# A change to a kernel

A Trainium2 kernel in raw Bass for eight cores. Each change is traced through the code before it is run; then its result is given, and at the end why.

## The inputs

From the reference program:

~~~python
D_MODEL = 2048
BATCH = 4
SEQ = 2048
DEPTH = 1
PLE_DIM = 256
EPS = 1e-6
NEG = -1e30
POOL_WIDTH = D_MODEL // 2
POOL_WINDOWS = (2, 4, 8, 16)
POOL_GROUPS = len(POOL_WINDOWS)
POOL_GROUP_DIM = POOL_WIDTH // POOL_GROUPS
HEAD_DIM = 128
N_HEADS = (D_MODEL // 2) // HEAD_DIM
N_KV_GROUPS = 2
HEADS_PER_GROUP = N_HEADS // N_KV_GROUPS
NSA_WIDTH = N_HEADS * HEAD_DIM
KV_WIDTH = N_KV_GROUPS * HEAD_DIM
N_BRANCH = 3
IN_WIDTH = POOL_WIDTH + NSA_WIDTH + 6 * KV_WIDTH + N_HEADS * N_BRANCH
ATTN_SCALE = HEAD_DIM ** -0.5
CMP_BLOCK = 32
CMP_STRIDE = 16
CMP_HIDDEN = 128
SEL_BLOCK = 64
N_SELECT = 16
SEL_QCHUNK = 32
WINDOW = 512
WIN_QBLOCK = 128
ROPE_THETA = 500000.0
ROPE_DIM = HEAD_DIM // 4
D_FF = -(-8 * D_MODEL // (3 * 256)) * 256
kernel_name = "hymba_pool_nsa_swiglu_ple"
def setup_inputs(seed: int = 0) -> dict:
    key = jax.random.key(seed)
    ks = jax.random.split(key, 24)
    f32 = jnp.float32
    L = DEPTH
    def nrm(k, shape, scale):
        return jax.random.normal(k, shape, f32) * scale
    def gain(k, shape):
        return 1.0 + 0.02 * jax.random.normal(k, shape, f32)
    return {
        'x': jax.random.normal(ks[0], (BATCH, SEQ, D_MODEL), f32),
        'p': jax.random.normal(ks[1], (DEPTH, BATCH, SEQ, PLE_DIM), f32),
        'in_norm_g': gain(ks[2], (L, D_MODEL)),
        'w_in': nrm(ks[3], (L, D_MODEL, IN_WIDTH), D_MODEL ** -0.5),
        'pool_w': nrm(ks[4], (L, POOL_GROUPS, POOL_GROUP_DIM, POOL_GROUP_DIM), POOL_GROUP_DIM ** -0.5),
        'pool_scale': gain(ks[5], (L, POOL_WIDTH)),
        'cmp_k_pe': nrm(ks[6], (L, CMP_BLOCK, HEAD_DIM), 0.02),
        'cmp_k_w1': nrm(ks[7], (L, CMP_BLOCK * HEAD_DIM, CMP_HIDDEN), (CMP_BLOCK * HEAD_DIM) ** -0.5),
        'cmp_k_w2': nrm(ks[8], (L, CMP_HIDDEN, HEAD_DIM), CMP_HIDDEN ** -0.5),
        'cmp_v_pe': nrm(ks[9], (L, CMP_BLOCK, HEAD_DIM), 0.02),
        'cmp_v_w1': nrm(ks[10], (L, CMP_BLOCK * HEAD_DIM, CMP_HIDDEN), (CMP_BLOCK * HEAD_DIM) ** -0.5),
        'cmp_v_w2': nrm(ks[11], (L, CMP_HIDDEN, HEAD_DIM), CMP_HIDDEN ** -0.5),
        'w_out': nrm(ks[12], (L, D_MODEL, D_MODEL), D_MODEL ** -0.5),
        'ffn_norm_g': gain(ks[13], (L, D_MODEL)),
        'w_gate': nrm(ks[14], (L, D_MODEL, D_FF), D_MODEL ** -0.5),
        'w_up': nrm(ks[15], (L, D_MODEL, D_FF), D_MODEL ** -0.5),
        'w_down': nrm(ks[16], (L, D_FF, D_MODEL), D_FF ** -0.5),
        'ple_norm_g': gain(ks[17], (L, D_MODEL)),
        'w_ple_gate': nrm(ks[18], (L, D_MODEL, D_MODEL), D_MODEL ** -0.5),
        'w_ple_proj': nrm(ks[19], (L, PLE_DIM, D_MODEL), PLE_DIM ** -0.5),
        'final_norm_g': gain(ks[20], (D_MODEL,)),
    }
~~~

## The kernel

This version passes the check below. Parts that the changes do not touch are left out, as marked.

~~~python
import numpy as np
from contextlib import ExitStack
import concourse.bass as bass
import concourse.mybir as mybir
from concourse.bass_utils import run_bass_kernel_spmd
F32 = mybir.dt.float32
BF16 = mybir.dt.bfloat16
AF = mybir.ActivationFunctionType
ALU = mybir.AluOpType
BIG = 1.0e30
SCALE = 128.0 ** -0.5
ARENA_BYTES = 212000
X_ORDER = [0, 1, 4, 6, 12, 2, 3, 5, 7, 13, 14, 15, 8, 9, 10, 11]
NQ_FF = [(0, 12), (12, 22), (22, 34), (34, 44)]
class Signal:
    def __init__(self, sem, counts, counted):
        self.sem = sem
        self.counts = counts
        self.counted = counted
        self.n = 0
    def up(self, point):
        self.n += 1
        self.counts[point] = self.n
        return self.sem, 1
    def landed(self, point):
        self.n += 16
        self.counts[point] = self.n
        return self.sem, 16
    def at(self, point):
        return self.sem, self.counts[point] if self.counted else 1
class Arena:
    def __init__(self, nc, nbytes):
        self.nbytes = nbytes
        self.t = nc.alloc_sbuf_tensor("arena", [128, nbytes // 4], F32)
# ... lines 35 to 51 left out
    def __init__(self, arena, start, end, name=""):
        self.a = arena
        self.p = start
        self.end = end
        self.name = name
    def take(self, shape, dtype=F32, parts=128):
        n = int(np.prod(shape)) * (2 if dtype == BF16 else 4)
        n = (n + 31) // 32 * 32
        off = self.p
        self.p += n
        assert self.p <= self.end, ("carver overflow", self.name, self.p, self.end)
        return self.a.view(off, shape, dtype, parts)
def plan_projection():
    plan = []
# ... lines 66 to 69 left out
    def bank(group, b=None):
        if b is None:
            b = turn[0] % 5
            turn[0] += 1
        before = tenant.get(b)
        tenant[b] = group
        return b, before
    def outer(kind, lts, banks, dcs):
        plan.append(("mm", kind, tuple(lts), tuple(banks), tuple(dcs)))
    def ev_a(kind, lt, b):
        sl = None
        if kind != 1:
            sl = stages[0] % 2
            stages[0] += 1
        plan.append(("eva", kind, lt, b, sl, stages[0] - 1))
        return sl, stages[0] - 1
    def ev_b(kind, lt, sl, nth):
        if kind != 1:
            plan.append(("evb", kind, lt, sl, nth))
    def step(new=None):
        done = None
        if begun:
            kind, lt, b = begun.pop(0)
            done = (kind, lt) + ev_a(kind, lt, b)
        if moved:
            ev_b(*moved.pop(0))
        if done is not None:
            moved.append(done)
        if new is not None:
            begun.append(new)
    def proj(kind, lt, extra=()):
        b, before = bank((kind, lt))
        outer(kind, (lt,), ((b, before),), range(16))
        step((kind, lt, b))
        plan.extend(extra)
    t4 = (0, 1, 2, 3)
    b0 = [bank((0, lt), lt) for lt in t4]
# ... lines 107 to 127 left out
    def prep(ch, j):
        if ch < 4 and (ch, j) not in prepared:
            prepared.add((ch, j))
            return [("prep", ch, j)]
        return []
    for ch in (1, 2, 3):
        lts = [4 * ch + i for i in range(4)]
        banks = [bank((0, lt)) for lt in lts]
        for j in range(8):
            plan.extend(prep(ch, j))
            if ch == 1 and j < 2:
                ev_b(*e[2 + j])
# ... lines 140 to 146 left out
        plan.append(("stat1", ch))
        begun.extend((0, lt, bb[0]) for lt, bb in zip(lts, banks))
        step()
        outer(1, lts[0:1], (b,), range(6, 16))
        step((1, lts[0], b[0]))
        plan.extend(prep(ch + 1, 0))
        spread = {2: ([("diag", 0)], [("bcast", 0), ("diag", 1)], [("bcast", 1)]),
                  3: ([("diag", 2)], [("bcast", 2), ("diag", 3)], [("bcast", 3)])}.get(ch, ([], [], []))
        proj(1, lts[1], spread[0])
        plan.extend(prep(ch + 1, 1))
        proj(1, lts[2], prep(ch + 1, 2) + spread[1])
        step()
# ... lines 159 to 168 left out
        b, before = bank((5, i))
# ... lines 170 to 175 left out
        step()
    return plan
FRATE = 80.0 / 150.0
AHEAD = 3
def plan_attention():
    steps = []
    extra = []
    for oi in range(16):
        ot = oi % 8
        ltq = 2 * ot + 1
        w0 = max(0, ltq - 4)
        ntot = ltq + 1 + (ltq + 1 - w0)
        at = {}
        if oi + 1 < 16:
            nxt = [("c0", oi + 1), ("c1", oi + 1), ("c1b", oi + 1)]
            if (oi + 1) % 8 >= 4:
                nxt += [("c2", oi + 1), ("c3", oi + 1)]
            for k, f in enumerate(nxt):
                at.setdefault((0, min(6, 3 + ot), min(6, 3 + ot), 8, ntot - 3)[k], []).append(f)
        n = 0
        for br in (1, 2):
            kts = list(range(0 if br == 1 else w0, ltq + 1))
            kts = [ltq] + kts[:-1] if len(kts) > 2 else kts
            for si, kt in enumerate(kts):
                steps.append((oi, br, kt, si, len(kts)))
                extra.append(at.get(n, []))
                n += 1
    fill = []
    waiting = []
    for gi in range(4):
        for q in range(4):
            for cc in range(2):
                n = (gi * 4 + q) * 2 + cc
                fill += [("u0", n), ("u1", n)]
                if cc == 1 and waiting:
                    fill.append(("yp", waiting.pop(0)))
            waiting.append(gi * 4 + q)
    fill.append(("yp", waiting.pop(0)))
    plan = []
    late = []
    held6 = [("c1b", 0)]
    held7 = [("c1b", 0)]
    def pour():
        f = fill.pop(0)
        if f[0] == "u0":
            plan.append(f + (held6[0],))
            held6[0] = ("u", f[1])
        elif f[0] == "u1":
            plan.append(f)
            plan.extend(late)
            late[:] = [("fin", f[1])]
        else:
            plan.extend(late)
            late[:] = []
            plan.append(f + (held6[0],))
            held6[0] = f
    def on7(what):
        plan.append(what + (held7[0],))
        held7[0] = what
    credit = 0.0
    loaded = False
    deferred = []
    nbank = 0
    for i in range(len(steps) + AHEAD):
        if i < len(steps):
            for f in extra[i]:
                if f[0] == "c0":
                    plan.append(f + (nbank,))
                    nbank += 1
                elif f[0] == "c3":
                    on7(f)
                else:
                    plan.append(f)
            plan.append(("A", i, nbank) + steps[i])
            nbank += 1
        credit = min(credit + FRATE, 4.0)
        if credit >= 1.0 and len(fill) > 1:
            pour()
            credit -= 1.0
        if len(fill) <= 1 and not loaded:
            plan.append(("wo",))
            loaded = True
        j = i - AHEAD
        if j >= 0:
            oi, br, kt, si, nst = steps[j]
            plan.append(("B", j) + steps[j])
            if si == nst - 1:
                plan.append(("ev", oi, br))
                if br == 2:
                    deferred.append([7, ("yt", oi)])
        for d in list(deferred):
            d[0] -= 1
            if d[0] <= 0:
                deferred.remove(d)
                on7(d[1])
    while fill:
        pour()
    assert len(deferred) == 1
    return plan, deferred[0][1] + (held7[0],), nbank
def plan_rest(end_of_attention):
    plan = []
    later = []
    count = {"n": 0, "sq": 0, "mid": 0, "norm": 0, "gu": 0, "dn": 0, "ss": 0, "gs": 0, "out": 0}
    def take(key):
        count[key] += 1
        return count[key] - 1
    def square(first):
        if first is None:
            return None
        return (take("sq"), "last" if first == "last" else "first" if first else take("mid"))
    def nsum(pc):
        return lambda: plan.append(("ns", take("norm"), pc))
    def nscale(pc, gi, out=False):
        def f():
            k = count["norm"] - 1
            base = None
            if out:
                base = count["out"]
                count["out"] += 16
            plan.append(("nb", k, pc))
            later.extend(("nx", k, pc, gi, m, base) for m in range(16))
        return f
    def flush():
        plan.extend(later)
        del later[:]
    def blocks(todo, hooks, rate=2):
        for i, f in enumerate(todo):
            f()
            plan.extend(later[:rate])
            del later[:rate]
            for h in hooks.get(i, ()):
                h()
    def o_block(q, mm, t):
        def f():
            m = X_ORDER[q * 4 + mm]
            plan.append(("o", take("n"), q, mm, m, t, square("last" if q == 3 and mm == 3 else q == 0 and mm == 0)))
        return f
    order = [(0, 0), (0, 1), (1, 0), (1, 1), (2, 0), (3, 0), (2, 1), (3, 1)]
    blocks([o_block(q, mm, t) for (q, t) in order for mm in range(4)],
           {0: [lambda: plan.extend([end_of_attention, ("hres",)])], 24: [nsum(0)], 26: [nscale(0, 0)]}, 4)
    flush()
    gu_last = {}
    dn_last = {}
    def g_block(g, half, ci, t):
        def f():
            n = take("n")
            take("n")
            gu_last[g] = n
            plan.append(("g", n, g, half, ci, t, take("ss")))
        return f
    def load_gu(g):
        plan.append(("ldg", g, gu_last.get(g - 2)))
    def load_dn(fq, mq):
        k = take("dn")
        plan.append(("ldd", k, fq, mq, dn_last.get(k - 2)))
        return k
    def d_block(k, fq, mq, mm, t, sq):
        def f():
            n = take("n")
            dn_last[k] = n
            c0, c1 = NQ_FF[fq]
            plan.append(("d", n, k, mm, mq * 4 + mm, t, c1 - c0, square(sq(mq * 4 + mm))))
        return f
# ... lines 339 to 370 left out
    def f_block(q, mm, pc):
        def f():
            n = take("n")
            take("n")
            m = q * 4 + mm
            plan.append(("f", n, q, mm, m, pc, take("gs"), square("last" if m == 15 else m == 0)))
        return f
# ... lines 378 to 385 left out
    plan.append(("root",))
    plan.extend(later[:1])
    del later[:1]
    nsum(3)()
    plan.extend(later[:2])
    del later[:2]
    plan.append(("nbl", count["norm"] - 1, take("n")))
# ... lines 393 to 395 left out
NPG = 6
GRP = [(0, 3), (3, NPG), (NPG, 9), (9, 12), (12, 16)]
PIECES = {0: (0, 0, 512), 1: (1, 0, 512), 2: (1, 0, 256), 3: (1, 256, 512)}
NOT_ = 14
def emit(counts, counted):
    nc = bass.Bass("TRN2", target_bir_lowering=False)
    def din(name, shape):
        return nc.dram_tensor(name, list(shape), F32, kind="ExternalInput").ap()
# ... lines 404 to 433 left out
    out_d = nc.dram_tensor("out", [16, 128, 1024], F32, kind="ExternalOutput").ap()
    st = ExitStack()
    A = Arena(nc, ARENA_BYTES)
    banks = st.enter_context(nc.psum_tensor("ps", [128, 4096], F32))[:].rearrange("p (b c) -> p b c", b=8)
    ps = [banks[:, i, :] for i in range(8)]
    psb = [p.bitcast(BF16) for p in ps]
    def signal(name):
        return Signal(st.enter_context(nc.semaphore(name)), counts.setdefault(name, {}), counted)
    def flat(ap):
        return ap.rearrange("p a b -> p (a b)")
    CONST_END = 26624
    CC = Carver(A, 0, CONST_END, "const")
# ... lines 446 to 458 left out
    GF_OFF = CC.p
# ... lines 460 to 473 left out
    PC = Carver(A, CONST_END, ARENA_BYTES, "persist")
    Q_OFF = PC.p
    qT = PC.take([2, 8, 4, 128], BF16)
    K_OFF = PC.p
    kall = PC.take([8, 2048], BF16)
    v1 = PC.take([4, 16, 132], BF16)
    YMIX_OFF = PC.p
    ymixT = PC.take([16, 1024], BF16)
    impr = PC.take([4, 32])
    T0 = PC.p
    assert T0 == 125952
    xg = A.view(T0, [16, 2048], BF16)
    SLOT = {"A": T0 + 65536, "B": YMIX_OFF + 16384, "C": Q_OFF}
    END0 = T0 + 65536 + 16384
    xs = [A.view(YMIX_OFF + 4096 * i, [2, 512]) for i in range(4)]
    TK = Carver(A, K_OFF, K_OFF + 16384, "prep")
# ... lines 490 to 493 left out
    EC = Carver(A, END0, ARENA_BYTES, "end")
# ... lines 495 to 497 left out
    GFC = Carver(A, GF_OFF, GF_OFF + 8192, "gfc")
    rstdB = GFC.take([8, 144])
    hid = GFC.take([3, 256])
    SMC = Carver(A, CC.p, CONST_END, "small")
    rs = [SMC.take([3, 4]) for _ in range(2)]
    impb = [SMC.take([32]) for _ in range(2)]
    impw = [GFC.take([32]) for _ in range(2)]
    m16 = [GFC.take([16]) for _ in range(2)]
# ... lines 506 to 511 left out
    AC = Carver(A, K_OFF + 16384, K_OFF + 32768, "attn")
# ... lines 513 to 519 left out
    PT = [A.view(END0 + 1024 * i, [4, 128], BF16) for i in range(4)]
    HID_OFF = GF_OFF + 4608
# ... lines 522 to 529 left out
    D_END = CONST_END + 65536
# ... lines 531 to 538 left out
    TMP = Carver(A, 768, 12288, "tmp")
# ... lines 540 to 543 left out
    GF = Carver(A, GF_OFF, GF_OFF + 8192, "gf")
# ... lines 545 to 577 left out
    v_xg, v_acc, v_st, v_rsc, v_dg, v_rt, v_rope, v_ev, v_co = (signal("v_" + n) for n in "xg acc st rsc dg rt rope ev co".split())
    v_rs, v_o1, v_o2, v_c1, v_top, v_sel, v_neg, v_yt, v_u, v_fin = (signal("v_" + n) for n in "rs o1 o2 c1 top sel neg yt u fin".split())
    v_add, v_mul, v_nr, v_nd, v_nx, v_fm, v_og = (signal("v_" + n) for n in "add mul nr nd nx fm og".split())
    p_one, p_v1, p_cmp, p_y, p_gelu, p_neg, p_u, p_acc, p_og = (signal("p_" + n) for n in "one v1 cmp y gelu neg u acc og".split())
# ... lines 582 to 586 left out
        def load_x(n):
            s.dma_start(out=flat(xs[n % 4]), in_=xin_d[n]).then_inc(*l_xs[n % 4].landed(n))
# ... lines 589 to 591 left out
        for step in P1:
# ... lines 593 to 607 left out
        def load_h(m):
            s.dma_start(out=flat(hres[m]), in_=xT_d[m]).then_inc(*l_h[m].landed("h"))
        score_of = {}
        value_of = {}
        for step in P2:
# ... lines 613 to 632 left out
        for step in P3:
# ... lines 634 to 657 left out
    def gpsimd(p):
        p.memset(ones_f, 1.0).then_inc(*p_one.up(0))
        p.memset(nstt[:, 7, :], 1e-6).then_inc(*p_one.up(1))
        def load_w(slot, key):
            w, src = {"A": wA, "B": wB, "C": wC}[slot], wB_d[key]
            for u in range(4):
                p.dma_start(out=flat(w[:, 4 * u:4 * u + 4, :]), in_=src[:, 2048 * u:2048 * (u + 1)]).then_inc(*l_w[slot, u].landed(key))
# ... lines 665 to 689 left out
        for step in P1:
            if step[0] == "hid" and step[2] == 1:
                kv = step[1]
                p.wait_ge(*a_hid.at((kv, 1)))
                p.tensor_tensor(out=y_, in0=y_, in1=x_, op=ALU.mult).then_inc(*p_y.up((kv, 0)))
                p.wait_ge(*p_y.at((kv, 0)))
                p.tensor_tensor(out=y_, in0=y_, in1=x_, op=ALU.add).then_inc(*p_y.up((kv, 1)))
            elif step[0] == "gelu":
                kv = step[1]
                p.wait_ge(*a_z.at(kv))
                for g in range(2):
                    p.tensor_tensor(out=geluT[:, 2 * kv + g, 0:127], in0=z_[:, 127 * g:127 * g + 127], in1=x_[:, 127 * g:127 * g + 127], op=ALU.mult).then_inc(*p_gelu.up((kv, g)))
        p.wait_ge(*p_gelu.at((1, 1)))
        p.dma_start(out=flat(wgates), in_=wG_d).then_inc(*l_wg.landed(0))
# ... lines 704 to 706 left out
        def load_u(c):
            p.dma_start(out=flat(Uc[c % 4]), in_=wU_d[c]).then_inc(*l_wU[c % 4].landed(c))
# ... lines 709 to 711 left out
        for step in P2:
            if step[0] == "u1":
# ... lines 714 to 718 left out
                while sh < 2 << gi:
                    if k == 0:
                        p.wait_ge(*v_u.at(n))
                        if n:
                            p.wait_ge(*v_fin.at(n - 1))
                    else:
                        p.wait_ge(*p_u.at((n, k - 1)))
# ... lines 726 to 734 left out
            elif step[0] == "ev" and step[2] == 1:
                oi = step[1]
                p.wait_ge(*v_c1.at(("o", oi)))
                p.wait_ge(*v_o1.at(oi))
                p.tensor_tensor(out=osel, in0=ocmp[oi % 2], in1=osel, op=ALU.add).then_inc(*p_oa.up(oi))
# ... lines 740 to 750 left out
        def load_gu(g):
            i = (g % 2) * 2
            p.dma_start(out=flat(wgu[i]), in_=wg_d[g]).then_inc(*l_gu[i].landed(g))
            p.dma_start(out=flat(wgu[i + 1]), in_=wu_d[g]).then_inc(*l_gu[i + 1].landed(g))
        p.wait_ge(*v_fin.at(31))
        p.wait_ge(*v_sel.at(15))
        p.dma_start(out=flat(pT), in_=pT_d).then_inc(*l_pT.landed(0))
        load_gu(0)
        added = None
        for step in P3:
# ... lines 761 to 792 left out
            elif step[0] == "tail":
                p.wait_ge(*a_bcS.at(0))
                for m in range(NPG):
                    p.tensor_tensor(out=og[:, m], in0=hres[m][:, 1, 256:512], in1=bcS, op=ALU.mult).then_inc(*p_og.up(m))
    def scalar(a):
        def square_x(n):
            k = n % 2
            a.wait_ge(*l_xs[n % 4].at(n))
            if n % 8 == 0:
                if n:
                    a.wait_ge(*v_acc.at(("F", n // 8 - 1)))
                a.activation(out=acc2, in_=xs[n % 4], func=AF.Square).then_inc(*a_sq.up(n))
            else:
                if n > 2:
                    a.wait_ge(*v_acc.at(n - 2 if (n - 2) % 8 else n - 4))
                a.activation(out=sqb[k], in_=xs[n % 4], func=AF.Square).then_inc(*a_sq.up(n))
        for step in P1:
# ... lines 810 to 864 left out
        for step in P2:
# ... lines 866 to 907 left out
        for step in P3:
# ... lines 909 to 942 left out
    def vector(v):
        for step in P1:
            if step[0] == "prep":
# ... lines 946 to 950 left out
                v.wait_ge(*l_xs[n % 4].at(n))
                v.tensor_scalar(out=xg[:, d, ch * 512:(ch + 1) * 512], in0=xs[n % 4][:, 0, :], scalar1=gcol[:, 3, d:d + 1], scalar2=None, op0=ALU.mult).then_inc(*v_xg.up(n))
                if j > 0:
                    v.wait_ge(*a_sq.at(n))
# ... lines 955 to 960 left out
            elif step[0] == "stat1":
                ch = step[1]
                v.wait_ge(*pe_st.at(ch))
                v.tensor_scalar(out=stt0[:, ch, 0:4], in0=ps[7][:, 0:4], scalar1=1.0 / 2048, scalar2=1e-6, op0=ALU.mult, op1=ALU.add).then_inc(*v_st.up(ch))
                v.wait_ge(*a_rt.at(ch))
                v.reciprocal(out=rsc[:, 4 * ch:4 * ch + 4], in_=stt0[:, ch, 4:8]).then_inc(*v_rsc.up(ch))
            elif step[0] == "diag":
                ch = step[1]
# ... lines 969 to 973 left out
                for j in range(4):
                    v.tensor_scalar(out=diag0[:, j], in0=ident_f, scalar1=rsc[:, 4 * ch + j:4 * ch + j + 1], scalar2=None, op0=ALU.mult).then_inc(*v_dg.up((ch, j)))
            elif step[0] == "eva" and step[1] != 1:
                _, kind, lt, b, sl, nth = step
                nh = 2 if kind == 0 else 4
                src = ps[b][:, 0:128 * nh].rearrange("p (h d) -> p h d", h=nh)
                c2 = cos2[:, lt, :].unsqueeze(1).to_broadcast([128, nh, 32])
                sA = sin2[:, lt, 0:16].unsqueeze(1).to_broadcast([128, nh, 16])
                sB = sin2[:, lt, 16:32].unsqueeze(1).to_broadcast([128, nh, 16])
                t1 = rtmp[sl][:, 0:nh]
                t2 = rtmp2[sl][:, 0:nh]
                r1 = rsc[:, lt:lt + 1]
                v.wait_ge(*a_ev.at((kind, lt)))
                if nth == 0:
                    v.wait_ge(*l_cos.at(0))
                    v.wait_ge(*l_sin.at(0))
                v.scalar_tensor_tensor(out=t1, in0=src[:, :, 0:32], scalar=r1, in1=c2, op0=ALU.mult, op1=ALU.mult).then_inc(*v_rt.up((nth, 0)))
                v.scalar_tensor_tensor(out=t2[:, :, 0:16], in0=src[:, :, 16:32], scalar=r1, in1=sA, op0=ALU.mult, op1=ALU.mult).then_inc(*v_rt.up((nth, 1)))
                v.scalar_tensor_tensor(out=t2[:, :, 16:32], in0=src[:, :, 0:16], scalar=r1, in1=sB, op0=ALU.mult, op1=ALU.mult).then_inc(*v_rt.up((nth, 2)))
                v.wait_ge(*v_rt.at((nth, 2)))
                v.tensor_tensor(out=stage[sl][:, 0:nh, 0:32], in0=t1, in1=t2, op=ALU.add).then_inc(*v_rope.up(nth))
            elif step[0] == "evb":
                _, kind, lt, sl, nth = step
                tb = 5 + sl
                pin = psb[tb][:, 0:512].rearrange("p (g t) -> p g t", g=4)
                v.wait_ge(*pe_tr.at(nth))
                if kind == 0:
                    v.tensor_copy(out=kph[:, :, :, 8 * lt:8 * lt + 8], in_=psb[tb][:, 0:512].rearrange("p (g n l) -> p g l n", g=4, l=16)).then_inc(*v_ev.up(nth))
                elif kind == 2:
                    v.tensor_copy(out=kall[:, 0:4, lt * 128:(lt + 1) * 128], in_=pin).then_inc(*v_ev.up(nth))
                else:
                    v.tensor_copy(out=qT[:, kind - 3, lt // 2], in_=pin).then_inc(*v_ev.up(nth))
            elif step[0] == "cout":
                g = step[1]
                v.wait_ge(*pe_co.at((g, 0)))
                if g == 0:
                    v.wait_ge(*p_cmp.at(("one", 1)))
                v.tensor_copy(out=kcmpT[:, g, 0:127], in_=ps[7][:, 0:127]).then_inc(*v_co.up((g, 0)))
                v.wait_ge(*pe_co.at((g, 1)))
                v.tensor_copy(out=vcmp1[0:127, g, 0:128], in_=ps[7][0:127, 128:256]).then_inc(*v_co.up((g, 1)))
            elif step[0] == "gate" and step[1] == 7:
                v.wait_ge(*a_gate.at(7))
                v.reciprocal(out=flat(gsig), in_=flat(gsig)).then_inc(*v_rs.up("gates"))
            elif step[0] == "c1":
                importance_and_scale(v, 0)
            elif step[0] == "c1b":
                weigh_compressed(v, 0)
        for step in P2:
            if step[0] == "c1":
                importance_and_scale(v, step[1])
            elif step[0] == "c1b":
                weigh_compressed(v, step[1])
            elif step[0] == "c2":
                oi = step[1]
                ii = oi % 2
                if oi == 4:
                    v.wait_ge(*l_selb.at(0))
                v.wait_ge(*v_c1.at(("imp", oi)))
                v.tensor_tensor(out=impb[ii], in0=impb[ii], in1=selbias[:, oi % 8, :], op=ALU.add).then_inc(*v_top.up((oi, 0)))
                v.wait_ge(*v_top.at((oi, 0)))
                v.max(out=m16[ii][:, 0:8], in_=impb[ii]).then_inc(*v_top.up((oi, 1)))
                v.wait_ge(*v_top.at((oi, 1)))
                v.match_replace(out=impw[ii], in_to_replace=m16[ii][:, 0:8], in_values=impb[ii], imm_value=-3.0e30).then_inc(*v_top.up((oi, 2)))
                v.wait_ge(*v_top.at((oi, 2)))
                v.max(out=m16[ii][:, 8:16], in_=impw[ii]).then_inc(*v_top.up((oi, 3)))
                v.wait_ge(*v_top.at((oi, 3)))
                v.tensor_scalar(out=m16[ii][:, 15:16], in0=m16[ii][:, 15:16], scalar1=-1.0e29, scalar2=None, op0=ALU.max).then_inc(*v_top.up((oi, 4)))
                v.wait_ge(*v_top.at((oi, 4)))
                v.tensor_scalar(out=selbf[ii], in0=impb[ii], scalar1=m16[ii][:, 15:16], scalar2=1.0, op0=ALU.is_ge, op1=ALU.subtract).then_inc(*v_sel.up(oi))
            elif step[0] == "c3":
                oi = step[1]
                if oi == 4:
                    v.wait_ge(*p_neg.at(0))
                v.wait_ge(*pe_neg.at(oi))
                v.tensor_copy(out=negT[0:32, oi % 8 - 4], in_=psb[7][0:32, 512:640]).then_inc(*v_neg.up(oi))
            elif step[0] == "ev":
                oi, br = step[1:]
                bk = 2 * br
                v.wait_ge(*pe_pv.at(end_of[oi, br]))
                r_ = branch_scale(v, oi, br, [(0, 4, heads(bk, 129, 128, 129))])
                if oi:
                    v.wait_ge(*p_ob.at(oi - 1))
                weigh(v, osel if br == 1 else oloc, heads(bk, 129, 0, 128), r_[:, 1, :]).then_inc(*(v_o1 if br == 1 else v_o2).up(oi))
            elif step[0] == "yt":
                transposed(v, step[1])
            elif step[0] == "u1":
                n = step[1]
                q = n // 2 % 4
                v.wait_ge(*pe_u.at(n))
                v.tensor_tensor(out=ubuf[n % 2], in0=ps6u, in1=rstdB[:, 2 * q:2 * q + 2, :], op=ALU.mult).then_inc(*v_u.up(n))
            elif step[0] == "fin":
                n = step[1]
                gi, q, cc = n // 8, n // 2 % 4, n % 2
                cur = sbuf2[gi % 2]
                pl = pooled[(n // 2) % 2][:, cc, :]
                v.wait_ge(*p_u.at((n, gi)))
                if n >= 4:
                    v.wait_ge(*pe_yp.at(n // 2 - 2))
                if q == 0:
                    v.scalar_tensor_tensor(out=pl.rearrange("p (a b) -> p a b", a=2), in0=cur[:, :, 16:144], scalar=0.5 / (1 << gi), in1=ubuf[n % 2][:, :, 16:144], op0=ALU.mult, op1=ALU.subtract).then_inc(*v_fin.up((n, 0)))
                    if n == 0:
                        v.wait_ge(*l_invc.at(0))
                    v.tensor_tensor(out=ptmp, in0=cur[:, 0, 16:32], in1=invc[:, gi, :], op=ALU.mult).then_inc(*v_fin.up((n, 1)))
                    v.wait_ge(*v_fin.at((n, 1)))
                    v.tensor_tensor(out=pl[:, 0:16], in0=ptmp, in1=ubuf[n % 2][:, 0, 16:32], op=ALU.subtract).then_inc(*v_fin.up(n))
                else:
                    v.scalar_tensor_tensor(out=pl.rearrange("p (a b) -> p a b", a=2), in0=cur[:, :, 16:144], scalar=0.5 / (1 << gi), in1=ubuf[n % 2][:, :, 16:144], op0=ALU.mult, op1=ALU.subtract).then_inc(*v_fin.up(n))
        for step in P3:
            if step[0] == "yt":
                transposed(v, step[1])
            elif step[0] == "o":
                _, n, q, mm, m, t, how = step
                v.wait_ge(*pe_blk.at(n))
                if t == 0:
                    v.wait_ge(*l_h[m].at("h"))
                v.tensor_tensor(out=hres[m][:, t, :], in0=ps[n % 6][:], in1=hres[m][:, t, :], op=ALU.add).then_inc(*v_add.up(n))
            elif step[0] == "g":
                _, n, g, half, ci, t, ss = step
                v.wait_ge(*pe_blk.at(n + 1))
                v.wait_ge(*a_sg.at(n))
                v.tensor_tensor(out=hT[:, ci, t * 512:(t + 1) * 512], in0=ps[(n + 1) % 6][:], in1=sgt[ss % 2], op=ALU.mult).then_inc(*v_mul.up(ss))
            elif step[0] == "d":
                _, n, k, mm, m, t, ncq, how = step
                v.wait_ge(*pe_blk.at(n))
                v.tensor_tensor(out=hres[m][:, t, :], in0=ps[n % 6][:], in1=hres[m][:, t, :], op=ALU.add).then_inc(*v_add.up(n))
            elif step[0] == "f":
                _, n, q, mm, m, pc, gs, how = step
                t, c0, c1 = PIECES[pc]
                g_ = sgt[gs % 2][:, 0:c1 - c0]
                h = hres[m][:, t, c0:c1]
                v.wait_ge(*a_sg.at(n))
                v.tensor_tensor(out=g_, in0=ps[(n + 1) % 6][:, 0:c1 - c0], in1=g_, op=ALU.mult).then_inc(*v_fm.up((gs, 0)))
                v.wait_ge(*v_fm.at((gs, 0)))
                v.tensor_tensor(out=h, in0=g_, in1=h, op=ALU.add).then_inc(*v_add.up(n))
            elif step[0] == "ns":
# ... lines 1109 to 1112 left out
                v.wait_ge(*a_ns.at(k))
                v.reciprocal(out=nstt[:, k, 8:8 + nj], in_=nstt[:, k, 4:4 + nj]).then_inc(*v_nr.up(k))
                v.wait_ge(*v_nr.at(k))
                for j in range(nj):
                    v.tensor_scalar(out=diagr[:, j], in0=ident_f, scalar1=nstt[:, k, 8 + j:9 + j], scalar2=None, op0=ALU.mult).then_inc(*v_nd.up((k, j)))
            elif step[0] == "nx":
                _, k, pc, gi, m, base = step
                t, c0, c1 = PIECES[pc]
                if m == 0:
                    v.wait_ge(*pe_nb.at(k))
                    v.wait_ge(*v_add.at(add_of[m15_of[k]]))
                if base is None:
                    dst = a2T[t][:, m, :]
                else:
                    b = (base + m) % NOT_
                    if base + m >= NOT_:
                        v.wait_ge(*d_out[b].at(("o", base + m - NOT_)))
                    dst = outt[b][:, 0:c1 - c0]
                v.scalar_tensor_tensor(out=dst, in0=hres[m][:, t, c0:c1], scalar=gcol[:, gi, m:m + 1], in1=ps[7][:, 0:c1 - c0], op0=ALU.mult, op1=ALU.mult).then_inc(*v_nx.up((k, m)))
            elif step[0] == "tail":
                v.wait_ge(*a_bcS.at(0))
                for m in range(NPG, 16):
                    v.scalar_tensor_tensor(out=og[:, m], in0=hres[m][:, 1, 256:512], scalar=gcol[:, 2, m:m + 1], in1=ps[nb_last % 6][:, 0:256], op0=ALU.mult, op1=ALU.mult).then_inc(*v_og.up(m))
    def heads(b, each, c0, c1):
        return banks[:, b:b + 2, 0:2 * each].rearrange("p b (r c) -> p b r c", r=2)[:, :, :, c0:c1]
    def pairs(ap):
        return ap.rearrange("p (b r) -> p b r", b=2)
    def branch_scale(v, oi, br, dens):
        r_ = rs[scale_no[oi, br] % 2]
        s0 = (oi // 8) * 12 + br
        if oi == 0 and br == 0:
            v.wait_ge(*v_rs.at("gates"))
        for i, (h0, h1, ap) in enumerate(dens):
            over_gate = gsig[:, oi % 8, s0 + 3 * h0:s0 + 3 * h1 - 2:3]
            if h1 - h0 == 4:
                v.scalar_tensor_tensor(out=pairs(r_[:, 0, :]), in0=ap[:, :, :, 0], scalar=1e-30, in1=pairs(over_gate), op0=ALU.add, op1=ALU.mult).then_inc(*v_rs.up((oi, br, i)))
            else:
                v.scalar_tensor_tensor(out=r_[:, 0, h0:h1], in0=ap, scalar=1e-30, in1=over_gate, op0=ALU.add, op1=ALU.mult).then_inc(*v_rs.up((oi, br, i)))
        v.wait_ge(*v_rs.at((oi, br, len(dens) - 1)))
        v.reciprocal(out=r_[:, 1, :], in_=r_[:, 0, :]).then_inc(*v_rs.up((oi, br, "r")))
        v.wait_ge(*v_rs.at((oi, br, "r")))
        return r_
    def weigh(v, out, values, r):
        return v.tensor_tensor(out=out.rearrange("p (b r) d -> p b r d", b=2), in0=values, in1=pairs(r).unsqueeze(3).to_broadcast([128, 2, 2, 128]), op=ALU.mult)
    def cmp_at(oi, r):
        if oi == 0:
            return (7, 340) if r == 3 else (6, 161 * r)
        return 4 + r // 2, 161 * (r % 2)
    def importance_and_scale(v, oi):
        v.wait_ge(*pe_c1.at((oi, 3)))
        if oi == 0:
            branch_scale(v, oi, 0, [(3, 4, ps[7][:, 468:469]), (0, 3, ps[6][:, 128:451:161])])
            return
        r_ = branch_scale(v, oi, 0, [(0, 4, heads(4, 161, 128, 129))])
        if oi % 8 >= 4:
            v.tensor_scalar(out=pairs(r_[:, 2, :]), in0=heads(4, 161, 128, 129)[:, :, :, 0], scalar1=1e-30, scalar2=None, op0=ALU.add).then_inc(*v_c1.up(("i", oi, 0)))
            v.wait_ge(*v_c1.at(("i", oi, 0)))
            v.reciprocal(out=r_[:, 2, :], in_=r_[:, 2, :]).then_inc(*v_c1.up(("i", oi, 1)))
            v.wait_ge(*v_c1.at(("i", oi, 1)))
            v.tensor_tensor(out=impr.rearrange("p (b r) s -> p b r s", b=2), in0=heads(4, 161, 129, 161), in1=pairs(r_[:, 2, :]).unsqueeze(3).to_broadcast([128, 2, 2, 32]), op=ALU.mult).then_inc(*v_c1.up(("i", oi, 2)))
            v.wait_ge(*v_c1.at(("i", oi, 2)))
            v.tensor_reduce(out=impb[oi % 2], in_=impr.rearrange("p r s -> p s r"), op=ALU.add, axis=mybir.AxisListType.X).then_inc(*v_c1.up(("imp", oi)))
    def weigh_compressed(v, oi):
        r_ = rs[scale_no[oi, 0] % 2]
        if oi >= 2:
            v.wait_ge(*p_oa.at(oi - 2))
        if oi == 0:
            v.tensor_scalar(out=ocmp[0][:, 3, :], in0=ps[7][:, 340:468], scalar1=r_[:, 1, 3:4], scalar2=None, op0=ALU.mult).then_inc(*v_c1.up("o3"))
            v.tensor_tensor(out=ocmp[0][:, 0:3, :], in0=ps[6][:, 0:483].rearrange("p (r c) -> p r c", r=3)[:, :, 0:128], in1=r_[:, 1, 0:3].unsqueeze(2).to_broadcast([128, 3, 128]), op=ALU.mult).then_inc(*v_c1.up(("o", 0)))
        else:
            weigh(v, ocmp[oi % 2], heads(4, 161, 0, 128), r_[:, 1, :]).then_inc(*v_c1.up(("o", oi)))
    def transposed(v, oi):
        g, ot = oi // 8, oi % 8
        v.wait_ge(*pe_yt.at(oi))
        v.tensor_copy(out=ymixT[:, 8 + g * 4:12 + g * 4, ot * 128:(ot + 1) * 128], in_=psb[7][:, 0:512].rearrange("p (r t) -> p r t", r=4)).then_inc(*v_yt.up(oi))
    end_of = {(step[2], step[3]): step[1] for step in P2 if step[0] == "B" and step[5] == step[6] - 1}
    scale_no = {(0, 0): 0}
    for step in P2:
        if step[0] in ("c1", "ev"):
            scale_no[step[1], step[2] if step[0] == "ev" else 0] = len(scale_no)
    nb_last = next(step[2] for step in P3 if step[0] == "nbl")
    m15_of = {}
    add_of = {}
    for i, step in enumerate(P3):
        if step[0] in ("o", "d", "f"):
            add_of[i] = step[1]
            recent = i
        elif step[0] == "nb":
            m15_of[step[1]] = recent
    def tensor(t):
        ready = set()
        scored7 = None
        def bank_left(before):
            if before is None:
                return
            if before[0] == 1:
                t.wait_ge(*a_ev.at(before))
            elif before[0] == 5:
                t.wait_ge(*a_gate.at(before[1]))
            else:
                t.wait_ge(*v_rope.at(rope_no[before]))
        for step in P1:
            if step[0] == "mm":
                _, kind, lts, banks, dcs = step
                slot = "ABCAB"[kind]
                w = w_of[kind]
                for dc in dcs:
                    if (kind, dc // 4) not in ready:
                        ready.add((kind, dc // 4))
                        t.wait_ge(*l_w[slot, dc // 4].at(kind))
                    for lt, (b, before) in zip(lts, banks):
                        if kind == 0 and lt == lts[0]:
                            n = lt // 4 * 8 + dc // 2
                            if dc % 2 == 0:
                                t.wait_ge(*v_xg.at(n))
                            else:
# ... lines 1229 to 1254 left out
            elif step[0] == "evb":
# ... lines 1256 to 1263 left out
                if sl == 1 and ("c1b", 0) in ready:
                    t.wait_ge(*v_c1.at(("o", 0)))
                for r in range(4):
                    mm = t.transpose(out=psb[5 + sl][:, r * 128:(r + 1) * 128], in_=stage[sl][:, r, :], identity=ident)
# ... lines 1268 to 1325 left out
        def bank_free(k):
            if k >= 2:
                t.wait_ge(*a_exp.at(k - 2))
            else:
                bank_left(last_in[k])
        def left6(before):
            if before[0] == "u":
                t.wait_ge(*v_u.at(before[1]))
            elif before[0] == "yp":
                t.wait_ge(*a_yp.at((before[1], 1)))
            else:
                t.wait_ge(*v_c1.at(("o", 0)))
                t.wait_ge(*v_ev.at(copied_all))
        def left7(before):
            if before[0] == "yt":
                t.wait_ge(*v_yt.at(before[1]))
            elif before[0] == "c3":
                t.wait_ge(*v_neg.at(before[1]))
            else:
                t.wait_ge(*v_c1.at(("o", 0)))
        def transposes(oi):
            t.wait_ge(*p_ob.at(oi))
            for r in range(4):
                mm = t.transpose(out=psb[7][:, r * 128:(r + 1) * 128], in_=obf[oi % 2][:, r, :], identity=ident)
            mm.then_inc(*pe_yt.up(oi))
        for step in P2:
# ... lines 1352 to 1358 left out
                if oi >= 2:
                    t.wait_ge(*v_o2.at(oi - 2))
                else:
                    t.wait_ge(*v_ev.at(copied_all))
                    bank_left(last_in[4])
                compressed_values(t, oi)
            elif step[0] == "c3":
                oi, before = step[1:]
                left7(before)
                t.wait_ge(*v_sel.at(oi))
                t.transpose(out=psb[7][0:32, 512:640], in_=selbf[oi % 2], identity=ident).then_inc(*pe_neg.up(oi))
            elif step[0] == "A":
                _, i, k, oi, br, kt, si, nst = step
                g, ot = oi // 8, oi % 8
                ltq = 2 * ot + 1
                row = (0 if br == 1 else 2) + g
                m = diag if kt == ltq else upst if br == 2 and kt == ltq - 4 else None
                chosen = br == 1 and ot >= 4 and kt < ltq
                if i == 0:
                    t.wait_ge(*v_ev.at(copied_all))
                    t.wait_ge(*a_ev.at((1, 15)))
                if chosen and si == 1:
                    t.wait_ge(*v_neg.at(oi))
                    if oi == 4:
                        t.wait_ge(*l_E.at(0))
                bank_free(k)
                mm = t.matmul(ps[k % 2][:], lhsT=kall[:, row, kt * 128:(kt + 1) * 128], rhs=qT[:, g, ot].rearrange("p r t -> p (r t)"), start=True, stop=(m is None and not chosen))
                if chosen:
                    mm = t.matmul(ps[k % 2][:].rearrange("p (r t) -> p r t", r=4), lhsT=Emat[:, kt, :], rhs=negT[:, ot - 4].unsqueeze(1).to_broadcast([128, 4, 128]), start=False, stop=(m is None))
                if m is not None:
                    mm = t.matmul(ps[k % 2][:].rearrange("p (r t) -> p r t", r=4), lhsT=ident, rhs=m.unsqueeze(1).to_broadcast([128, 4, 128]), start=False, stop=True)
                mm.then_inc(*pe_s.up(k))
            elif step[0] == "B":
                _, i, oi, br, kt, si, nst = step
                vk = (0 if br == 1 else 2) + oi // 8
                t.wait_ge(*a_exp.at(exp_of[i]))
                if si == 0 and br == 1:
                    if oi:
                        t.wait_ge(*v_o1.at(oi - 1))
                    else:
                        bank_left(last_in[2])
                        bank_left(last_in[3])
                elif si == 0:
                    if oi < 15:
                        t.wait_ge(*v_c1.at(("o", oi + 1)))
                    else:
                        t.wait_ge(*v_o2.at(14))
                for r in range(4):
                    mm = t.matmul(ps[2 * br + r // 2][:, 129 * (r % 2):129 * (r % 2) + 129], lhsT=PT[i % 4][:, r, :], rhs=v1[:, vk, kt, 0:129], start=(si == 0 and r % 2 == 0), stop=(si == nst - 1), skip_group_check=True)
                mm.then_inc(*pe_pv.up(i))
            elif step[0] == "yt":
                left7(step[2])
                transposes(step[1])
            elif step[0] in ("u0", "u1"):
                n = step[1]
                gi, q, cc = n // 8, n // 2 % 4, n % 2
                c = gi * 2 + cc
                h = 8 if step[0] == "u1" else 0
                if h == 0:
                    left6(step[2])
                    if q == 0:
                        t.wait_ge(*l_wU[c % 4].at(c))
                for dc in range(h, h + 8):
                    mm = t.matmul(ps6u, lhsT=Uc[c % 4][:, dc, :], rhs=xg8[:, dc, 2 * q:2 * q + 2, 112:256], start=(dc == 0), stop=(dc == 15))
                if h:
                    mm.then_inc(*pe_u.up(n))
            elif step[0] == "yp":
                m, before = step[1:]
                gi, q = m // 4, m % 4
                if m == 0:
                    t.wait_ge(*l_pw.at(0))
                t.wait_ge(*v_fin.at(2 * m + 1))
                left6(before)
                for dch in range(2):
                    for cc in range(2):
                        mm = t.matmul(ps[6][:, dch * 256:(dch + 1) * 256], lhsT=poolw[:, gi, cc, dch * 128:(dch + 1) * 128], rhs=pooled[m % 2][:, cc, :], start=(cc == 0 and dch == 0), stop=(cc == 1), skip_group_check=True)
                mm.then_inc(*pe_yp.up(m))
        left = {}
        def block_bank(n):
            if n >= 6:
                kind, key = left[n - 6]
                if kind == "add":
                    t.wait_ge(*v_add.at(key))
                elif kind == "sg":
                    t.wait_ge(*a_sg.at(key))
                elif kind == "mul":
                    t.wait_ge(*v_mul.at(key))
                else:
                    t.wait_ge(*v_fm.at(key))
# ... lines 1448 to 1455 left out
        for step in P3:
# ... lines 1457 to 1557 left out
    def compressed_scores(t, oi, b):
        g, ot = oi // 8, oi % 8
        t.matmul(ps[b][:], lhsT=kcmpT[:, g, :], rhs=qT[:, g, ot].rearrange("p r t -> p (r t)"), start=True, stop=False)
        m = cvalid[:, ot * 128:(ot + 1) * 128]
        return t.matmul(ps[b][:].rearrange("p (r t) -> p r t", r=4), lhsT=ident, rhs=m.unsqueeze(1).to_broadcast([128, 4, 128]), start=False, stop=True)
    def compressed_values(t, oi):
        for r in range(4):
            b, c0 = cmp_at(oi, r)
            t.matmul(ps[b][:, c0:c0 + 161], lhsT=PTc[:, r, :], rhs=vcmp1[:, oi // 8, 0:161], start=(r in ((0, 3) if oi == 0 else (0, 2))), stop=True, skip_group_check=True).then_inc(*pe_c1.up((oi, r)))
# ... lines 1567 to 1571 left out
    for step in P1:
# ... lines 1573 to 1587 left out
    for step in P3:
# ... lines 1589 to 1592 left out
        if step[0] in ("o", "d", "f") and step[-1] is not None:
# ... lines 1594 to 1611 left out
def build():
    counts = {}
    emit(counts, False)
    return emit(counts, True)
def _tile_cols(W, c0, n):
    return np.ascontiguousarray(W[:, c0:c0 + n].reshape(16, 128, n).transpose(1, 0, 2).reshape(128, 16 * n))
def _consts(th):
    f32 = np.float32
    off = 128 * (1 - th)
    L = np.arange(2048)
# ... lines 1622 to 1627 left out
    def tokmaj(a):
        w = a.shape[1]
        return np.ascontiguousarray(a.reshape(16, 128, w).transpose(1, 0, 2).reshape(128, 16 * w))
# ... lines 1631 to 1643 left out
    E = np.zeros((128, 16, 128), f32)
# ... lines 1645 to 1661 left out
def _own_local():
    return np.concatenate([np.arange(256 * i + 128, 256 * i + 256) for i in range(8)])
def _tile_wide(W):
    return np.ascontiguousarray(W.reshape(16, 128, 512).transpose(1, 0, 2).reshape(128, 16 * 512))
# ... lines 1666 to 1713 left out
_NC_CACHE = {}
# ... lines 1715 to 1731 left out
~~~

## The check

Each version is built for the chip and then run in the instruction-level simulator with its race detector on. The run must end, and the outputs must be finite and agree with the reference within bounds. A version can fail by a data race, a semaphore race, a deadlock, NaN or inf, wrong values, a read of memory that it has not written, or a refusal by the build. The simulator fills memory that was never written with NaN and refuses most reads of bytes that still belong to an earlier tile. The race detector takes semaphore waits and drains, with what follows from them, as order. Queue order serves between TensorE's matmuls and transposes, except in the row-tile case below; on another engine it does not order a compute instruction's write after an earlier compute instruction's read, whatever the distance. It also counts as data races, when nothing orders them, two engines on one PSUM bank and 32-partition quadrant, reads included; two matmuls from different row tiles of one tiling mode into one bank and quadrant; and two Pool instructions in which different Q7 cores both read or both write the same 16 partitions, the cores being counted from each operand's start partition. A wait on an engine's compute instruction covers its earlier compute instructions. Most reads of SBUF or PSUM bytes last written under another tensor's name are refused, padding included.

## Change 1, to the kernel above

~~~diff
--- before.py
+++ after.py
@@ -217,18 +217,21 @@
     held7 = [("c1b", 0)]
     def pour():
         f = fill.pop(0)
+        due = []
         if f[0] == "u0":
             plan.append(f + (held6[0],))
             held6[0] = ("u", f[1])
         elif f[0] == "u1":
             plan.append(f)
-            plan.extend(late)
+            due = late[:]
             late[:] = [("fin", f[1])]
         else:
-            plan.extend(late)
-            late[:] = []
+            if ("fin", 2 * f[1] + 1) in late:
+                plan.extend(late)
+                late[:] = []
             plan.append(f + (held6[0],))
             held6[0] = f
+        return due
     def on7(what):
         plan.append(what + (held7[0],))
         held7[0] = what
@@ -249,8 +252,9 @@
             plan.append(("A", i, nbank) + steps[i])
             nbank += 1
         credit = min(credit + FRATE, 4.0)
+        due = []
         if credit >= 1.0 and len(fill) > 1:
-            pour()
+            due = pour()
             credit -= 1.0
         if len(fill) <= 1 and not loaded:
             plan.append(("wo",))
@@ -263,13 +267,14 @@
                 plan.append(("ev", oi, br))
                 if br == 2:
                     deferred.append([7, ("yt", oi)])
+        plan.extend(due)
         for d in list(deferred):
             d[0] -= 1
             if d[0] <= 0:
                 deferred.remove(d)
                 on7(d[1])
     while fill:
-        pour()
+        plan.extend(pour())
     assert len(deferred) == 1
     return plan, deferred[0][1] + (held7[0],), nbank
 def plan_rest(end_of_attention):
@@ -1015,14 +1020,16 @@
                 v.wait_ge(*a_gate.at(7))
                 v.reciprocal(out=flat(gsig), in_=flat(gsig)).then_inc(*v_rs.up("gates"))
             elif step[0] == "c1":
-                importance_and_scale(v, 0)
+                scale_compressed(v, 0)
             elif step[0] == "c1b":
                 weigh_compressed(v, 0)
         for step in P2:
             if step[0] == "c1":
-                importance_and_scale(v, step[1])
+                scale_compressed(v, step[1])
             elif step[0] == "c1b":
                 weigh_compressed(v, step[1])
+                if step[1] % 8 >= 4:
+                    importance(v, step[1])
             elif step[0] == "c2":
                 oi = step[1]
                 ii = oi % 2
@@ -1060,6 +1067,8 @@
                 n = step[1]
                 q = n // 2 % 4
                 v.wait_ge(*pe_u.at(n))
+                if n >= 2:
+                    v.wait_ge(*v_fin.at(n - 2))
                 v.tensor_tensor(out=ubuf[n % 2], in0=ps6u, in1=rstdB[:, 2 * q:2 * q + 2, :], op=ALU.mult).then_inc(*v_u.up(n))
             elif step[0] == "fin":
                 n = step[1]
@@ -1158,20 +1167,21 @@
         if oi == 0:
             return (7, 340) if r == 3 else (6, 161 * r)
         return 4 + r // 2, 161 * (r % 2)
-    def importance_and_scale(v, oi):
+    def scale_compressed(v, oi):
         v.wait_ge(*pe_c1.at((oi, 3)))
         if oi == 0:
             branch_scale(v, oi, 0, [(3, 4, ps[7][:, 468:469]), (0, 3, ps[6][:, 128:451:161])])
             return
-        r_ = branch_scale(v, oi, 0, [(0, 4, heads(4, 161, 128, 129))])
-        if oi % 8 >= 4:
-            v.tensor_scalar(out=pairs(r_[:, 2, :]), in0=heads(4, 161, 128, 129)[:, :, :, 0], scalar1=1e-30, scalar2=None, op0=ALU.add).then_inc(*v_c1.up(("i", oi, 0)))
-            v.wait_ge(*v_c1.at(("i", oi, 0)))
-            v.reciprocal(out=r_[:, 2, :], in_=r_[:, 2, :]).then_inc(*v_c1.up(("i", oi, 1)))
-            v.wait_ge(*v_c1.at(("i", oi, 1)))
-            v.tensor_tensor(out=impr.rearrange("p (b r) s -> p b r s", b=2), in0=heads(4, 161, 129, 161), in1=pairs(r_[:, 2, :]).unsqueeze(3).to_broadcast([128, 2, 2, 32]), op=ALU.mult).then_inc(*v_c1.up(("i", oi, 2)))
-            v.wait_ge(*v_c1.at(("i", oi, 2)))
-            v.tensor_reduce(out=impb[oi % 2], in_=impr.rearrange("p r s -> p s r"), op=ALU.add, axis=mybir.AxisListType.X).then_inc(*v_c1.up(("imp", oi)))
+        branch_scale(v, oi, 0, [(0, 4, heads(4, 161, 128, 129))])
+    def importance(v, oi):
+        r_ = rs[scale_no[oi, 0] % 2]
+        v.tensor_scalar(out=pairs(r_[:, 2, :]), in0=heads(4, 161, 128, 129)[:, :, :, 0], scalar1=1e-30, scalar2=None, op0=ALU.add).then_inc(*v_c1.up(("i", oi, 0)))
+        v.wait_ge(*v_c1.at(("i", oi, 0)))
+        v.reciprocal(out=r_[:, 2, :], in_=r_[:, 2, :]).then_inc(*v_c1.up(("i", oi, 1)))
+        v.wait_ge(*v_c1.at(("i", oi, 1)))
+        v.tensor_tensor(out=impr.rearrange("p (b r) s -> p b r s", b=2), in0=heads(4, 161, 129, 161), in1=pairs(r_[:, 2, :]).unsqueeze(3).to_broadcast([128, 2, 2, 32]), op=ALU.mult).then_inc(*v_c1.up(("i", oi, 2)))
+        v.wait_ge(*v_c1.at(("i", oi, 2)))
+        v.tensor_reduce(out=impb[oi % 2], in_=impr.rearrange("p r s -> p s r"), op=ALU.add, axis=mybir.AxisListType.X).then_inc(*v_c1.up(("imp", oi)))
     def weigh_compressed(v, oi):
         r_ = rs[scale_no[oi, 0] % 2]
         if oi >= 2:
@@ -1181,6 +1191,8 @@
             v.tensor_tensor(out=ocmp[0][:, 0:3, :], in0=ps[6][:, 0:483].rearrange("p (r c) -> p r c", r=3)[:, :, 0:128], in1=r_[:, 1, 0:3].unsqueeze(2).to_broadcast([128, 3, 128]), op=ALU.mult).then_inc(*v_c1.up(("o", 0)))
         else:
             weigh(v, ocmp[oi % 2], heads(4, 161, 0, 128), r_[:, 1, :]).then_inc(*v_c1.up(("o", oi)))
+    def compressed_read(oi):
+        return ("i", oi, 2) if oi % 8 >= 4 else ("o", oi)
     def transposed(v, oi):
         g, ot = oi // 8, oi % 8
         v.wait_ge(*pe_yt.at(oi))
@@ -1400,7 +1412,7 @@
                         bank_left(last_in[3])
                 elif si == 0:
                     if oi < 15:
-                        t.wait_ge(*v_c1.at(("o", oi + 1)))
+                        t.wait_ge(*v_c1.at(compressed_read(oi + 1)))
                     else:
                         t.wait_ge(*v_o2.at(14))
                 for r in range(4):
~~~

### Trace

1. The hunks in order.
 - `pour`: collects `due`. On `u1` the previous `late` goes to `due` instead of straight into the plan; on `yp`, `late` is flushed only if it holds `("fin", 2 * f[1] + 1)`.
 - `plan_attention` loop: `due` is appended after the `B`/`ev` block; the closing `while fill` appends it at once.
 - `vector` P1 and P2: `c1` calls `scale_compressed`; `c1b` calls `weigh_compressed`, then `importance` when `oi % 8 >= 4` (banks 4 and 5, `rs`, `impr`, `impb`, `v_c1`).
 - `u1` on Vector: new wait `v_fin.at(n - 2)` before writing `ubuf[n % 2]`.
 - `importance_and_scale` is split in two; the instructions are the same.
 - New `compressed_read(oi)`; TensorE's first window `B` waits on that point.

2. Fill order by hand. The list is u0,u1 (0), u0,u1 (1), u0,u1 (2), u0,u1 (3), yp 0, u0,u1 (4), u0,u1 (5), yp 1, and so on. Thus yp m follows u1(2m+3), and yp 15 is last.
 - u1(0): `due` empty, `late` = fin 0. u1(1): `due` = fin 0, `late` = fin 1. u1(2): fin 1 out. u1(3): fin 2 out, `late` = fin 3.
 - yp 0 looks for fin 1, which is already out; fin 3 stays late. u1(4) sends fin 3.
 - Middle: u1(18) sends fin 17, and yp 8 comes after u1(19).
 - End: u1(31) sends fin 30; yp 14 looks for fin 29, not in `late`; yp 15 looks for fin 31, finds it and flushes it first.
 Every fin is emitted exactly once, and always in rising order.

3. Does each yp still find its fin earlier in the plan? TensorE waits `v_fin.at(2 * m + 1)`. Fin 2m+1 is placed at the end of the iteration that pours u1(2m+2). At most one pour per iteration is made, so yp m is at least one iteration later. In the last case `plan.extend(late)` stands just before yp 15.

4. Could the new place of fin close a cycle? Vector now runs u1(n), possibly `ev`, then fin(n-1). Pool's u1(n) waits `v_u.at(n)` and `v_fin.at(n - 1)`.
 - Between them Vector may stop at `ev(oi, br)`: `pe_pv.at(end_of[oi, br])` and `p_ob.at(oi - 1)`. The second comes from Pool work at an earlier iteration, ahead of Pool's u1(n).
 - The `B` giving `pe_pv` waits on `a_exp`, `v_o1.at(oi - 1)` or `v_c1`, all from Vector steps ahead of that `ev`. TensorE's u0/u1 ahead of it need, `u0(0)` apart, `v_u.at(n-1)` or `a_yp`, from earlier pours, and at q == 0 also `l_wU`, whose load Pool starts before P2 or at an earlier u1.
 - Pool's own `ev` br 1 waits `v_o1.at(oi)`, and Pool's u1(n) ahead of it needs fin(n-1), which follows `ev` on Vector. Vector's `ev` does not need Pool's same-iteration `ev`, so both move.
 - fin(n) for n >= 4 waits `pe_yp.at(n // 2 - 2)`: fin 4 needs yp 0, planned before u0(4), while fin 4 leaves with u1(5). fin 31 needs yp 13, far earlier.
 No cycle stands in the printed lines.

5. `ubuf` reuse. u1(2) writes `ubuf[0]`, read by Pool's work and by fin(0). The new wait names fin(0), which was emitted at u1(1)'s iteration, so the point lies earlier on Vector's own queue. fin(0) waited `p_u.at((0, 0))`, so Pool's reads are covered too. For n = 31 the wait is fin 29, emitted with u1(30). Counts are filled on the first `emit` pass. The self-wait can always be met.

6. `ptmp` and `pooled`. fin(1) overwrites `ptmp` after fin(0) read it: u1(2) lies between and waits `v_fin.at(0)`. The same holds for 8 and 9, with u1(10). `pooled[(n // 2) % 2]` keeps the `pe_yp` wait. Pool's writes into `sbuf2` for n still wait `v_fin.at(n - 1)`, wherever that fin stands.

7. fin 31 moves far. About 216 steps exist at 80/150 pours each, so yp 14 is poured mid-attention, and the last entry waits for `while fill`. Fin 31 therefore now follows the last `ev`, where it formerly preceded yp 14. Who frees its buffers? Pool states `p.wait_ge(*v_fin.at(31))` before `pT` and `load_gu(0)`, which still covers it. Pool's `wo` and Sync's P2 loads are in omitted lines; whether one of them used a later Vector point as cover cannot be told from what is printed.

8. The `importance` move. `c1` and `c1b` share the index `min(6, 3 + ot)` and are adjacent, so no `ev` falls between and `rs[scale_no[oi, 0] % 2]` is still this scale's. The PSUM data is ready: `scale_compressed` waited `pe_c1.at((oi, 3))`. Weigh reads `r_[:, 1, :]` after the `"r"` wait in `branch_scale` and writes `ocmp[oi % 2]` after `p_oa.at(oi - 2)`.

9. Banks 4 and 5 are now read after `("o", oi)`. Which TensorE writes follow? First, window `B` of oi-1, si 0. Its wait at oi = 3 is `compressed_read(4)` = `("i", 4, 2)`, the tensor_tensor that is the last PSUM reader; the reduce after it reads only `impr`. At oi = 7 the argument is 8, giving `("o", 8)`, with no importance for 8. At oi = 14: `("i", 15, 2)`. At oi = 15: `v_o2.at(14)`. The next compressed values come after the window eviction, through `v_o2.at(oi - 2)`. The PSUM page of the Trainium skill makes any two engines on one bank and quadrant at once a collision; this wait separates them.

10. Other waits on `("o", ...)`: Pool needs only `ocmp`; `left6`, `left7` and the P1 transposes name oi 0, which has no importance. `v_c1` is raised by Vector alone in queue order, so the reordered counts agree with the points.

11. Is that `B` planned after `c1b`? At ot = 0, `c1b` is at index 3 and the window `B` at 2 + 3 = 5. At ot = 3: 6 against 8 + 3 = 11. `c2` at 8 waits `("imp", oi)`, later than `c1b` on Vector. No deadlock there.

12. Writes after reads on Vector inside `importance`. `impr`: the last reduce was awaited by `c2` of oi-1 through `("imp", oi-1)`. `r_[:, 2, :]`: its reader two uses back was awaited through `("i", oi-2, 2)`. `impb[oi % 2]`: its last reader, the `v_sel` instruction of oi-2, precedes later `v_rs` waits, and a wait covers earlier instructions. `r_[:, 1, :]`: weigh of scale s-2 comes before the waits of scale s-1, so it is covered as well.

13. Weighing: each moved read has a wait moved with it, and the fin delay gets its own wait. The riskiest new access is `importance` reading banks 4 and 5 after `("o", oi)`, closed by `t.wait_ge(*v_c1.at(compressed_read(oi + 1)))`. What remains is an omitted sync load relying on fin 31's old place, which would be a data race. The forecast is a pass.

Verdict before the run: it passes the check (chance of passing: 86 in 100).

### Result

The version passed the check. It also gave the right result on a Trainium2 chip.

## Why change 1 passed

A near version failed with a data race:

~~~text
RaceCondition: Single-core race (core 0)
WRITE(arena) without proper synchronization with prior op READ(arena) which is DVE instruction #376, but this WRITE is only synchronized with DVE instructions through #374.
Prior Instruction I-14103 : DVE TensorScalarPtr out=[dt.bfloat16@arena_set+11840:[[106000, 128], [1, 256]]] in=[dt.float32@arena_set+2064:[[53000, 128], [144, 2], [1, 128]], 0.5, dt.float32@arena_set+4736:[[53000, 128], [144, 2], [1, 128]]] op0=AluOpType.mult reverse0=False op1=AluOpType.subtract reverse1=False apply_transpose=False is_tensor_scalar_addr=False is_scalar_tensor_tensor=True is_tensor_tensor_scan=False negate_second_output=False  update:S[v_fin]++1
[cut]
~~~

From that version to this one:

~~~diff
--- before.py
+++ after.py
@@ -1068,4 +1068,6 @@
                 q = n // 2 % 4
                 v.wait_ge(*pe_u.at(n))
+                if n >= 2:
+                    v.wait_ge(*v_fin.at(n - 2))
                 v.tensor_tensor(out=ubuf[n % 2], in0=ps6u, in1=rstdB[:, 2 * q:2 * q + 2, :], op=ALU.mult).then_inc(*v_u.up(n))
             elif step[0] == "fin":
~~~

The easiest place to break is `ubuf[n % 2]`, which `u1(n)` rewrites and fin n-2 reads as `in1`.

Formerly `plan.extend(late)` before a `yp` put fin 2m+3 ahead of `u1(2m+4)`. Its `p_u` wait covered fin 2m+2, because Pool had waited `v_fin.at(n - 1)`. For `u1(2m+5)`, `left6` waited `v_u.at(2m+4)`, issued after fin 2m+3. This reaches `u1(4)` and later; `u1(2)` and `u1(3)` precede the first `yp`, so there fin n-2 already fell between, and by the plan the `v_rs` waits of an `ev` came after it.

With fin delayed, fin n-2 falls between `u1(n-1)` and `u1(n)`. TensorE's `left6` then sees at most `u1(n-1)` or an older `yp`, so the cover is gone unless another wait, such as one of an `ev`, `c1` or `c2`, happens to fall between. The added `v.wait_ge(*v_fin.at(n - 2))` restores the order.

The near version lacks only that wait. Its message names a DVE read with scalar 0.5, `update:S[v_fin]++1`, two inputs of 2 by 128 at stride 144: the `scalar_tensor_tensor` of a fin with gi = 0, #376, synchronized only through #374. The writer is cut off, but the only line that differs is the wait in front of the `ubuf` write, and Pool's work for n already waits `v_fin.at(n - 1)`; the writer is thus the `ubuf` write of a later `u1`. The deciding rule is the check's: off TensorE, queue order does not order a compute instruction's write after an earlier compute instruction's read. The Trainium skill calls the VectorE queue strict FIFO; the near version on a chip is not run.

The trace in hindsight. Step 5 decided it: it ties the `ubuf` rewrite to fin n-2 and the new wait, the very access in the near version's message. It did not say what had protected it before.

Step 12 overreaches at the second group. "the last reduce was awaited by `c2` of oi-1" fails for oi = 12: the previous reduce is that of oi = 7, and its `c2` awaited it. "awaited through `("i", oi-2, 2)`" fails for 12 and 13; the earlier ones are 6 and 7. The same holds for `impb`: for 12 and 13 the last reader is the `v_sel` instruction of 6 and 7, not of oi-2. The conclusions stand.

Step 4 counts `a_exp` among waits "all from Vector steps"; by its prefix it is ScalarE's signal, whose lines are not printed. Its list also leaves out `v_o2.at(14)`, which the window `B` of oi = 15 waits on.

Step 13 ranks `importance` riskiest, while the near run shows `ubuf`. Step 7 left open an unseen sync load relying on fin 31's place; the pass settles that for the check. The count of 216 steps recounts correctly.

To carry over. When a double buffer's reader is delayed in a Vector queue, find which semaphore path formerly ordered that read before the rewrite two trips later. Check that the new order still has such a path or an explicit wait.
